# A change to a kernel

A Trainium2 kernel in raw Bass. Each change is traced through the code before it is run; then its result is given, and at the end why.

## The inputs

From the reference program:

~~~python
D_MODEL = 1024
BATCH = 1
SEQ = 256
DEPTH = 2
CHUNK = 64
HEAD_DIM = 64
ATTN_WIDTH = D_MODEL // 2
RWKV_WIDTH = D_MODEL - ATTN_WIDTH
N_Q_HEADS = ATTN_WIDTH // HEAD_DIM
N_KV_HEADS = 2
GQA_GROUP = N_Q_HEADS // N_KV_HEADS
KV_WIDTH = N_KV_HEADS * HEAD_DIM
WINDOW = 128
WINDOW_CHUNKS = WINDOW // CHUNK
N_RWKV_HEADS = RWKV_WIDTH // HEAD_DIM
DECAY_LORA = max(32, int(round(1.8 * D_MODEL ** 0.5 / 32)) * 32)
AAA_LORA = max(32, int(round(1.8 * D_MODEL ** 0.5 / 32)) * 32)
GATE_LORA = max(32, int(round(0.6 * D_MODEL ** 0.8 / 32)) * 32)
RWKV_LNX_EPS = 64e-5
PEER_HEADS = 8
PEER_TOPK = 16
N_SUBKEYS = 128
N_EXPERTS = N_SUBKEYS * N_SUBKEYS
PEER_HALF = 128
PEER_TOKEN_BLOCK = 128
PLE_DIM = 256
NORM_EPS = 1e-6
NEG_INF = -1e30
OFF_Q = 0
OFF_K = OFF_Q + ATTN_WIDTH
OFF_V = OFF_K + KV_WIDTH
OFF_RWKV = OFF_V + KV_WIDTH
RWKV_IN = 3 * RWKV_WIDTH + DECAY_LORA + AAA_LORA + GATE_LORA
IN_WIDTH = OFF_RWKV + RWKV_IN
kernel_name = "hybrid_swa_rwkv7_peer_block"
~~~

The reference program's inputs, by name, type and shape:

~~~text
x: float32 [1, 256, 1024]
p: float32 [2, 1, 256, 256]
norm_mix: float32 [2, 1024]
w_in: float32 [2, 1024, 2592]
b_in: float32 [2, 2592]
attn_sinks: float32 [2, 8]
attn_out_norm: float32 [2, 512]
rwkv_mu: float32 [2, 1824]
rwkv_w0: float32 [2, 512]
rwkv_w_up: float32 [2, 64, 512]
rwkv_a0: float32 [2, 512]
rwkv_a_up: float32 [2, 64, 512]
rwkv_g_up: float32 [2, 160, 512]
rwkv_k_k: float32 [2, 512]
rwkv_k_a: float32 [2, 512]
rwkv_r_k: float32 [2, 8, 64]
rwkv_lnx_w: float32 [2, 512]
rwkv_lnx_b: float32 [2, 512]
w_out: float32 [2, 1024, 1024]
norm_ffn: float32 [2, 1024]
peer_wq: float32 [2, 1024, 2048]
peer_keys: float32 [2, 2, 128, 128]
peer_u: float32 [2, 16384, 1024]
peer_v: float32 [2, 16384, 1024]
norm_ple: float32 [2, 1024]
ple_proj: float32 [2, 256, 1024]
ple_gate: float32 [2, 1024, 1024]
norm_final: float32 [1024]
~~~

## The kernel

This version passes the check below. Parts that the changes do not touch are left out, as marked.

~~~python
from contextlib import ExitStack
import numpy as np
import concourse.bass as bass
from concourse import mybir
F32 = mybir.dt.float32
F32R = mybir.dt.float32r
F16 = mybir.dt.float16
U32 = mybir.dt.uint32
ALU = mybir.AluOpType
ACT = mybir.ActivationFunctionType
AX = mybir.AxisListType
P = 128
DEPTH, SEQ, D = 2, 256, 1024
TB = SEQ // P
KT = D // P
CHUNK, HD, NH, NKV = 64, 64, 8, 2
NCHUNK = SEQ // CHUNK
EPS, LNX_EPS = 1e-6, 64e-5
EXP_MINUS_HALF = float(np.exp(-0.5))
SLOPES = [float(2.0 ** (-8.0 * (h + 1) / NH)) for h in range(NH)]
RW_TILES, IN_TILES = 15, 21
QKV_TILES, T_K, T_V = 6, 4, 5
T_LORA, T_GATE = 12, 13
PH, TOPK, NSUB = 8, 16, 128
HC = 2 * PH
SLOTS = PH * TOPK
STARTS, WIDTHS = (0, 48, 80), (48, 32, 48)
NQ, WIDEST = len(WIDTHS), max(WIDTHS)
HELD = WIDTHS[0] + WIDTHS[1]
JOINT = NSUB - HELD
GROUP = 8
NGROUPS = SEQ // GROUP
REP = 8
GATE_UP = 2.0 ** 15
A_EXP, A_TOP, A_LOOP = 32, 44, 48
RING, SLABW = 4, 2048
S_IN, S_LORA, S_OUT, S_WQ, S_PEER, S_PLE, S_LAST, S_ALL = 0, 11, 12, 16, 24, 152, 156, 160
S_UV, S_VV = S_PEER + HELD // 2, S_PEER + HELD // 2 + JOINT
DEEP = 4
N_PRE, N_ALL = 45, 311
WQ_DVE = 4
N_EARLY = N_PRE - (HC - WQ_DVE)
POOL_WQ = HC - WQ_DVE
POOL_U = A_LOOP
POOL_ALL = POOL_WQ + POOL_U
DVE_U, DVE_V, DVE_ALL = HELD - POOL_U, 2 * NSUB - HELD, N_ALL - POOL_ALL
C_UV, C_VV = HELD, HELD + 2 * JOINT
C_GMIX, C_GFFN, C_GPLE, C_BIN, C_MU = 0, 8, 16, 24, 45
C_W0, C_A0, C_KK, C_KA, C_RK, C_LNW, C_LNB, C_AN, C_SINK, C_KEYS = 60, 64, 68, 72, 76, 80, 84, 88, 92, 100
NVEC = C_KEYS + 2 * NSUB
K_ID, K_ONES, K_PMASK, K_LMASK, K_EYE, K_RESET, K_DIST0, K_DIST1, K_IOTA, K_IOTA16 = 0, 128, 256, 384, 768, 832, 1088, 1216, 1472, 1600
NCONST = 1616
LEVELS = 6
PT_BANKS, AOT_BANKS = (3, 0, 1, 2, 3, 0), (2, 3)
def fills(layer, n):
    per_layer = S_ALL // RING - (1 if n % RING else 0)
    return layer * per_layer + n // RING + 1
def place_of(s):
    return s % HELD
def half(c):
    return slice(64 * c, 64 * c + 64)
def side(h, c):
    return (c + h) % 2
def skewed(h):
    return h // 2 if h % 2 == 0 else (h // 2 + 2) % 4
TOK_BANKS = (0, 4, 6)
PROD_BANKS = (0, 1, 2, 3, 4, 5, 6, 7)
SCAN_ORDER = (0, 1, 2, 3, 5, 4, 7, 6)
B_SA, B_Y, B_RHS, B_ST = 0, 2, 4, 6
def two_groups(g):
    order = []
    for i in range(4):
        order += [(4 * g + i, 0), (4 * g + 4 + i, 1)]
    for i in range(4):
        order += [(4 * g + i, 1), (4 * g + 4 + i, 0)]
    return order
class Tile:
    def __init__(self, layer, slab, half, count, low, by_pool):
        self.layer, self.slab, self.half, self.count, self.low, self.by_pool = layer, slab, half, count, low, by_pool
def projection_tile(layer, stage, k):
    slab, first = {"in": (S_IN, 0), "out": (S_OUT, IN_TILES), "wq": (S_WQ, IN_TILES + KT), "ple": (S_PLE, N_PRE)}[stage]
    peer = stage == "ple"
    by_pool = stage == "wq" and k >= WQ_DVE
    low = layer * POOL_ALL + k - WQ_DVE if by_pool else layer * DVE_ALL + first + k + (DVE_U + DVE_V - POOL_WQ) * peer
    return Tile(layer, slab + k // 2, k % 2, layer * N_ALL + first + k + 2 * NSUB * peer, low, by_pool)
def hybrid_encoder(nc, x, w_slabs, peer_slabs, vecs, consts, p_t, g_final, out):
    with ExitStack() as ctx:
        def sem(name):
            return ctx.enter_context(nc.semaphore(name))
        first = (nc.sbuf_base + 31) // 32 * 8
        def place(name, at, shape, dt=F32):
            return nc.alloc_sbuf_tensor_at(name, [P] + shape, dt, offset=4 * (first + at))
        xres = place("xres", 0, [TB, D])
        hTh = place("hTh", 2048, [KT, SEQ], F32R)
        hTl = place("hTl", 4096, [KT, SEQ], F32R)
        ring = place("ring", 6144, [RING, SLABW])
        cst = place("cst", 14336, [NCONST])
        gate_sum = place("gate_sum", 16016, [WIDTHS[1], GROUP])
        vec = place("vec", 16400, [DEPTH, NVEC])
        pTh = place("pTh", 17120, [DEPTH, 2, SEQ], F32R)
        pTl = place("pTl", 18144, [DEPTH, 2, SEQ], F32R)
        stat = place("stat", 19168, [256])
        M = 19424
        high = place("high", M, [DEEP, D], F32R)
        low = place("low", M + DEEP * D, [DEEP, D], F32R)
        R = M + 8192
        zeros = place("zeros", R + 25088, [P])
        iota_half = place("iota_half", R + 25216, [NSUB], F16)
        praw = place("praw", R + 24064, [DEPTH, 2, SEQ])
        xn = place("xn", R, [TB, D])
        gfin = place("gfin", R + 6144, [D])
# ... lines 112 to 126 left out
        PX = (place("PX0", M + 4096, [TB * NH, CHUNK]), place("PX1", M + 7168, [TB * NH, CHUNK]))
        X = place("X", R + 9216, [TB * NH, CHUNK])
        XS = place("XS", R + 10240, [TB * NH, CHUNK])
        XT = place("XT", R + 21504, [TB * NH, CHUNK])
# ... lines 131 to 150 left out
        ST = place("ST", R + 20480, [2, 4, HD])
# ... lines 152 to 155 left out
        GA = place("GA", R, [HELD, SEQ])
        WH = place("WH", R + 20480, [2, SEQ], F32R)
        WL = place("WL", R + 20992, [2, SEQ], F32R)
# ... lines 159 to 179 left out
        PS = ctx.enter_context(nc.psum_tensor("PS", [P, 8, 512], F32))
# ... lines 181 to 197 left out
        filled = [sem(f"filled{i}") for i in range(RING)]
        part_hi, low_dve, low_pool, part_used = (sem(n) for n in ("part_hi", "low_dve", "low_pool", "part_used"))
        zeros_made = sem("zeros_made")
        sumsq, rms, xn_ready, xT_ps, hT_hi, hT_lo = (sem(n) for n in ("sumsq", "rms", "xn_ready", "xT_ps", "hT_hi", "hT_lo"))
        x_ready, out_ps, gate_ps = (sem(n) for n in ("x_ready", "out_ps", "gate_ps"))
        bq_ready, in_evac, r_mixed, r_scaled, mixed = (sem(n) for n in ("bq_ready", "in_evac", "r_mixed", "r_scaled", "mixed"))
        vtA_ps, vtA_ready, sc_ps, lg_made, nm_ready, p_ready = (sem(n) for n in ("vtA_ps", "vtA_ready", "sc_ps", "lg_made", "nm_ready", "p_ready"))
        pT_ps, pT_ready, pv_ps, ao_ready, ao_ssq, ao_ms, ao_rms, ao_normed, aoT_ps, yTa_hi, yTa_ready = (
            sem(n) for n in ("pT_ps", "pT_ready", "pv_ps", "ao_ready", "ao_ssq", "ao_ms", "ao_rms", "ao_normed", "aoT_ps", "yTa_hi", "yTa_ready"))
        lora_in, lora_ps, gates_ready, g_ready = (sem(n) for n in ("lora_in", "lora_ps", "gates_ready", "g_ready"))
        kk_ready = sem("kk_ready")
        sqk_ready, kss_ps, kss_max, knorm, rn_ps, csum_ready, decay_ready = (
            sem(n) for n in ("sqk_ready", "kss_ps", "kss_max", "knorm", "rn_ps", "csum_ready", "decay_ready"))
        rk_ready, bonus_ps, bonus_ready, bkt_ready, tok_ps, tok_ready = (
            sem(n) for n in ("rk_ready", "bonus_ps", "bonus_ready", "bkt_ready", "tok_ps", "tok_ready"))
        prod_ps, prod_ready, prod_raw, kprod_ready, m_ps, xm_ready, px_ready, xpt_ps, x_ps, x_made, xs_ps, xs_made = (
            sem(n) for n in ("prod_ps", "prod_ready", "prod_raw", "kprod_ready", "m_ps", "xm_ready", "px_ready", "xpt_ps", "x_ps", "x_made", "xs_ps", "xs_made"))
        rhs_ps, rhs_ready, sa_ps, sa_ready, y_ps, y_ready, st_ps, st_ready, wend_ready = (
            sem(n) for n in ("rhs_ps", "rhs_ready", "sa_ps", "sa_ready", "y_ps", "y_ready", "st_ps", "st_ready", "wend_ready"))
        yc_ready, ysq_ready, yv_ready, ystd, yn_ready, yT_ps, yg_ready, yTr_hi, yTr_ready = (
            sem(n) for n in ("yc_ready", "ysq_ready", "yv_ready", "ystd", "yn_ready", "yT_ps", "yg_ready", "yTr_hi", "yTr_ready"))
        q_ready, psc_ps, psc_ready = (sem(n) for n in ("q_ready", "psc_ps", "psc_ready"))
        bd_ready, bexp_ready, slot_ready, slot_ps, slot_T = (sem(n) for n in ("bd_ready", "bexp_ready", "slot_ready", "slot_ps", "slot_T"))
        parts_made, repeated = sem("parts_made"), sem("repeated")
        is_i2_made, hots_made, spread_ps, gates_summed, gated = (sem(n) for n in ("is_i2_made", "hots_made", "spread_ps", "gates_summed", "gated"))
        ga_ready, w_hi, w_lo, peer_ps = (sem(n) for n in ("ga_ready", "w_hi", "w_lo", "peer_ps"))
        sgm_ready, ple_sum = (sem(n) for n in ("sgm_ready", "ple_sum"))
        out_ready, out_done = sem("out_ready"), sem("out_done")
        dve_step, act_step, pool_step = sem("dve_step"), sem("act_step"), sem("pool_step")
        block = ctx.enter_context(nc.Block())
        def raw(slab, part):
            return ring[:, slab % RING, part * D:(part + 1) * D]
        c0 = [N_ALL * L + N_PRE for L in range(DEPTH)]
# ... lines 231 to 234 left out
        def _(sp):
# ... lines 236 to 238 left out
            def load(layer, n, src):
                sp.dma_start(ring[:, n % RING, :], src).then_inc(filled[n % RING], 16)
            def wait_free(L, n):
# ... lines 242 to 246 left out
                elif before < S_LORA:
                    sp.wait_ge(low_dve, projection_tile(Lb, "in", min(2 * before + 1, IN_TILES - 1)).low + 1)
                elif before < S_WQ:
                    sp.wait_ge(low_dve, projection_tile(Lb, "out", 2 * (before - S_OUT) + 1).low + 1)
                elif before < S_PEER:
                    tile = projection_tile(Lb, "wq", 2 * (before - S_WQ) + 1)
                    sp.wait_ge(low_pool if tile.by_pool else low_dve, tile.low + 1)
                elif before >= S_PLE:
                    sp.wait_ge(low_dve, projection_tile(Lb, "ple", 2 * (before - S_PLE) + 1).low + 1)
                else:
                    sp.wait_ge(low_dve, v0[L] + DVE_V - 2 * (S_PLE - 1 - before))
            for L in range(DEPTH):
# ... lines 259 to 279 left out
                with sp.Fori(0, (S_PLE - S_VV) // RING - 1) as i:
                    for j in range(RING):
                        sp.wait_ge(low_dve, v0[L] + 2 * JOINT + 2 * (RING * i + j) + 2)
                        load(L, j, peer_slabs[L, RING * i + (j + S_VV - S_PEER + RING)])
                for n in range(S_PLE, S_LAST + 1):
# ... lines 285 to 298 left out
            def link(ins):
                steps[0] += 1
                ins.then_inc(pool_step, 1)
                pool.wait_ge(pool_step, steps[0])
            def norm(r):
                for tb in range(TB):
                    pool.wait_ge(sumsq, TB * r + tb + 1)
                    link(pool.tensor_scalar(rstd[:, tb:tb + 1], ssq[:, tb:tb + 1], EPS, None, ALU.add))
                    pool.tensor_tensor(rstd[:, tb:tb + 1], rstd[:, tb:tb + 1], minus_half, ALU.pow).then_inc(rms, 1)
# ... lines 308 to 326 left out
                def split_tile(half, place, count, j):
                    pool.wait_ge(part_hi, count + 1)
                    b = (c0[L] + j) % DEEP
                    pool.tensor_tensor(low[:, b], ring[:, place, half * D:(half + 1) * D], high[:, b].bitcast(F32), ALU.subtract).then_inc(low_pool, 1)
# ... lines 331 to 336 left out
        def _(act):
            steps = [0]
            def link(ins):
                steps[0] += 1
                ins.then_inc(act_step, 1)
                act.wait_ge(act_step, steps[0])
            def split(tile):
                if tile.count >= DEEP:
                    act.wait_ge(part_used, tile.count - DEEP + 1)
                act.wait_ge(filled[tile.slab % RING], 16 * fills(tile.layer, tile.slab))
                act.copy(high[:, tile.count % DEEP], raw(tile.slab, tile.half)).then_inc(part_hi, 1)
# ... lines 348 to 361 left out
            for L in range(DEPTH):
                V = vec[:, L]
                def early():
                    if L:
                        for k in range(1, 3):
                            split(projection_tile(L, "in", k))
                    else:
                        split(projection_tile(L, "in", 0))
                        act.wait_ge(in_v, 16)
# ... lines 371 to 376 left out
                def exps(tb):
                    act.wait_ge(nm_ready, TB * L + tb + 1)
                    lg = lg1 if tb else lg0
                    for h in range(NH):
                        c = tb * NH + h
                        act.activation(lg[:, h], lg[:, h], ACT.Exp, bias=anm[:, c:c + 1], accum_out=arow[:, c:c + 1])
                    act.activation(asink[:, tb * NH:(tb + 1) * NH], asink[:, tb * NH:(tb + 1) * NH], ACT.Exp).then_inc(p_ready, 1)
                def evacuate_pT(n):
                    act.wait_ge(pT_ps, 6 * L + n + 1)
                    src = PS[:, PT_BANKS[n]]
                    if n < 2:
                        act.copy(PT0[:, 4 * n:4 * n + 4], src.rearrange("p (a b) -> p a b", a=4)).then_inc(pT_ready, 1)
                    else:
                        act.copy(PT1[:, 2 * (n - 2):2 * (n - 1)], src.rearrange("p (a c b) -> p a c b", a=2, c=2)).then_inc(pT_ready, 1)
# ... lines 391 to 449 left out
                def token_order(n):
                    act.wait_ge(tok_ps, 2 * (3 * L + n + 1))
                    act.copy((vtok, btok, ktok)[n][:], PS[:, TOK_BANKS[n]:TOK_BANKS[n] + 2]).then_inc(tok_ready, 1)
# ... lines 453 to 463 left out
                def second_copies(n0):
                    act.wait_ge(xs_ps, n0 + 2)
                    act.copy(pair(XS, 0), PS[:, 4:6, 0:4 * CHUNK]).then_inc(xs_made, 2)
                for lv in range(LEVELS - 1):
                    n0 = 4 * ((LEVELS - 1) * L + lv)
                    for g in (0, 2):
                        act.wait_ge(x_ps, n0 + g + 2)
                        act.copy(pair(X, g), PS[:, g:g + 2, 0:4 * CHUNK]).then_inc(x_made, 2)
                        if g == 0:
                            second_copies(n0)
# ... lines 474 to 477 left out
                def square(c):
                    act.wait_ge(yc_ready, NCHUNK * L + c + 1)
                    act.activation(quarter(ysq, c), quarter(yc, c), ACT.Square, scale=HD ** -0.5).then_inc(ysq_ready, 1)
                def root(c):
                    act.wait_ge(yv_ready, NCHUNK * L + c + 1)
                    act.activation(gvar[:, 4 * c:4 * c + 4], gvar[:, 4 * c:4 * c + 4], ACT.Sqrt).then_inc(ystd, 1)
# ... lines 484 to 495 left out
                for n in range(2):
                    split(projection_tile(L, "out", 4 + n))
                    act.wait_ge(yg_ready, 2 * L + n + 1)
                    act.copy(hTh[:, 4 + 2 * n:6 + 2 * n], ytmp[:, 2 * n:2 * n + 2]).then_inc(yTr_hi, 1)
                for k in range(6, KT):
                    split(projection_tile(L, "out", k))
                for k in range(2):
                    split(projection_tile(L, "wq", k))
                def rest():
                    for k in range(2, 4):
                        split(projection_tile(L, "wq", k))
                norm(3 * L + 1, V[:, C_GFFN:C_GFFN + KT], rest)
                act.activation(stat[:, 152:153], minus_half, ACT.Gelu)
                def split_tile(count, j, place, half, fill):
                    act.wait_ge(part_used, c0[L] + count - DEEP + 1)
                    act.wait_ge(filled[place], fill)
                    act.copy(high[:, (c0[L] + j) % DEEP], ring[:, place, half * D:(half + 1) * D]).then_inc(part_hi, 1)
                def split_u(i, j):
                    split_tile(8 * i + j, j, j // 2 % RING, j % 2, 16 * fills(L, S_PEER + j // 2) + 16 * i)
                def scores_out(m):
                    act.wait_ge(psc_ps, HC * L + m + 1)
                    act.copy(sc[:, :, m], PS[:, m % 4, 0:SEQ].rearrange("p (a b) -> p a b", a=TB)).then_inc(psc_ready, 1)
                for m in range(HC):
                    tile = projection_tile(L, "wq", m)
                    act.wait_ge(part_used, tile.count + 1)
                    act.copy(qT[:, m], PS[:, 4 + m % 4, 0:SEQ]).then_inc(q_ready, 1)
                    if m + 4 < HC:
# ... lines 523 to 527 left out
                scores_out(HC - 1)
                def gelu(place, j):
                    act.activation(GA[:, bass.ds(place, 1)], PS[:, 6 + j % 2:7 + j % 2, 0:SEQ], ACT.Gelu).then_inc(ga_ready, 1)
                def split_uv(i, j, v):
                    split_tile(2 * RING * i + (C_UV + 2 * j + v), 2 * j + v, j % RING, v, 16 * fills(L, S_UV + j) + 16 * i)
                def split_vv(i, j):
                    split_tile(8 * i + (C_VV + j), j, j // 2 % RING, j % 2, 16 * fills(L, S_VV + j // 2) + 16 * i)
                def split_w(s, place, j, v_before):
                    act.wait_ge(part_used, c0[L] + 1 + v_before)
                    act.copy(WH[:, j % 2:j % 2 + 1], GA[:, bass.ds(place, 1)]).then_inc(w_hi, 1)
                g0 = NGROUPS * NQ * L
                def repeat(g, group, b):
                    if L or not isinstance(g, int) or g > 1:
                        act.wait_ge(hots_made, g0 - 1 + g)
                    tokens = bass.ds(GROUP * group, GROUP)
                    act.copy(repeats[:, b], decoded[:, :, tokens].unsqueeze(3).broadcast_to([P, 4, GROUP, REP])).then_inc(repeated, 1)
# ... lines 544 to 555 left out
                        act.wait_ge(bd_ready, TB * (L + 1))
                        act.activation(slot[:, 2], slot[:, 2], ACT.Exp).then_inc(bexp_ready, 1)
                    if e == A_TOP:
                        act.wait_ge(parts_made, L + 1)
                        repeat(0, 0, 0)
                        repeat(1, 1, 1)
                for e in range(A_LOOP, HELD):
                    if e < HELD - 4:
                        split_u((e + DEEP) // 8, (e + DEEP) % 8)
                    else:
                        split_uv(0, (e - HELD + 4) // 2, (e - HELD + 4) % 2)
                    gelu(e, e)
                    repeat(e - A_LOOP + 2, (e - A_LOOP + 2) % NGROUPS, e % 2)
                act.wait_ge(gated, NGROUPS * (NQ * L + 1))
                split_w(0, 0, 0, 0)
                def step(i, j, s, spreading=True):
                    act.wait_ge(w_lo, NSUB * L + 1 + s)
                    split_uv(i, j + 2, 0)
                    gelu(s, j)
                    split_w(s + 1, s + 1, j + 1, C_UV + 2 * s - 1)
                    split_uv(i, j + 2, 1)
                    if spreading:
                        repeat(s + (NGROUPS + 2), (s + 2) % NGROUPS if isinstance(s, int) else s + 2, j % 2)
                with act.Fori(0, NGROUPS // RING - 1) as i:
                    for j in range(RING):
                        step(i, j, RING * i + j)
                for s in range(NGROUPS - RING, JOINT - 2):
                    step(s // RING, s % RING, s, s < NGROUPS)
                for s in range(JOINT - 2, JOINT):
                    act.wait_ge(w_lo, NSUB * L + 1 + s)
                    act.wait_ge(part_used, c0[L] + C_UV + 2 * s + 1)
                    gelu(s, s)
                    if s + 1 == STARTS[1]:
                        act.wait_ge(gated, NGROUPS * (NQ * L + 2))
                    split_w(s + 1, s + 1, s + 1, C_UV + 2 * s - 1)
                    for n in ((0,), (1, 2))[s - JOINT + 2]:
                        split_vv(0, n)
                def late(n, i, j, place, more=True, again=False):
                    split_w(n, place, j + 1, C_VV - 1 + n)
                    if more:
                        split_vv(i, j + 3)
                    if again:
                        repeat(n + (2 * NGROUPS + 2), n + 2, j % 2)
                with act.Fori(0, NGROUPS // 8 - 1) as i:
                    for j in range(8):
                        late(8 * i + j, i, j, 8 * i + (j + JOINT + 1), again=True)
                for n in range(NGROUPS - 8, NGROUPS):
# ... lines 603 to 613 left out
                for k in range(KT):
                    act.wait_ge(xT_ps, 4 * (3 * L + 2) + k // 2 + 1)
                    act.activation(hTh[:, k], PS[:, k // 2, (k % 2) * SEQ:(k % 2 + 1) * SEQ], ACT.Identity, scale=V[:, C_GPLE + k:C_GPLE + k + 1]).then_inc(hT_hi, 1)
                norm(3 * L + 2, None)
                for k in range(5, 10):
                    split(projection_tile(L, "ple", k))
                act.activation(ahead, minus_half, ACT.Sigmoid)
                for n in range(4):
# ... lines 622 to 625 left out
                    else:
                        act.wait_ge(part_used, projection_tile(L, "ple", KT + 1).count + 1)
                    act.wait_ge(rms, TB * (3 * L + 2) + n // 2 + 1)
                    act.activation(sgm[:, n // 2, (n % 2) * 512:(n % 2 + 1) * 512], PS[:, n], ACT.Sigmoid, scale=rstd[:, n // 2:n // 2 + 1]).then_inc(sgm_ready, 1)
            norm(3 * DEPTH, None)
        @block.vector
        def _(dve):
            steps = [0]
            def link(ins):
                steps[0] += 1
                ins.then_inc(dve_step, 1)
                dve.wait_ge(dve_step, steps[0])
            def split(tile):
                dve.wait_ge(part_hi, tile.count + 1)
                b = tile.count % DEEP
                dve.tensor_tensor(low[:, b], raw(tile.slab, tile.half), high[:, b].bitcast(F32), ALU.subtract).then_inc(low_dve, 1)
            def norm(r, gain, meanwhile=None):
                for tb in range(TB):
                    dve.wait_ge(rms, TB * r + tb + 1)
                    dve.tensor_scalar(xn[:, tb], xres[:, tb], rstd[:, tb:tb + 1], None, ALU.mult).then_inc(xn_ready, 1)
                if meanwhile:
                    meanwhile()
                transposed_lows(r, gain)
            def transposed_lows(r, gain):
                for k in range(KT):
                    dve.wait_ge(hT_hi, KT * r + k // 2 * 2 + 2)
                    dve.scalar_tensor_tensor(hTl[:, k], PS[:, k // 2, (k % 2) * SEQ:(k % 2 + 1) * SEQ], gain[:, k:k + 1],
                                             hTh[:, k].bitcast(F32), ALU.mult, ALU.subtract).then_inc(hT_lo, 1)
            def bc(col, n):
                return col.unsqueeze(2).broadcast_to([P, col.shape[1], n])
            for L in range(DEPTH):
                V = vec[:, L]
                def early():
                    if L:
                        split(projection_tile(L, "in", 1))
                    else:
                        split(projection_tile(L, "in", 0))
                        dve.wait_ge(in_v, 16)
# ... lines 664 to 676 left out
                def logits(tb, h0, h1, banks):
                    nk = P * (tb + 1)
                    dist = cst[:, K_DIST1:K_DIST1 + nk] if tb else cst[:, K_DIST0:K_DIST0 + nk]
                    for h in range(h0, h1):
                        at, per = (h - h0) * nk, 512 // nk
                        src = PS[:, banks[(h - h0) // per], at % 512:at % 512 + nk]
                        ins = dve.scalar_tensor_tensor((lg1 if tb else lg0)[:, h], dist, -SLOPES[h], src, ALU.mult, ALU.add)
                    ins.then_inc(lg_made, 1)
                def maxima(tb):
                    c = slice(tb * NH, (tb + 1) * NH)
                    link(dve.tensor_reduce(amax[:, c], (lg1 if tb else lg0)[:], AX.X, ALU.max))
                    link(dve.tensor_tensor(amax[:, c], amax[:, c], sinks, ALU.max))
                    dve.tensor_scalar(anm[:, c], amax[:, c], -1.0, None, ALU.mult)
                    dve.tensor_tensor(asink[:, c], sinks, amax[:, c], ALU.subtract).then_inc(nm_ready, 1)
# ... lines 691 to 774 left out
                def product(n):
                    dve.wait_ge(prod_ps, 8 * L + n + 1)
                    s, q = 8 * (n // 2 % 2) + n % 2, n // 4
                    dve.tensor_tensor(prods[:, s:s + 7:2, 2 * q:2 * q + 2].rearrange("p s j b -> p s (j b)"),
                                      PS[:, PROD_BANKS[n]].rearrange("p (s b) -> p s b", s=4), pm, ALU.mult).then_inc(prod_ready, 1)
# ... lines 780 to 794 left out
                def second_copies(lv):
                    dve.wait_ge(xs_ps, 4 * ((LEVELS - 1) * L + lv) + 4)
                    dve.tensor_copy(pair(XS, 2), PS[:, 6:8, 0:4 * CHUNK]).then_inc(xs_made, 2)
# ... lines 798 to 891 left out
                def split_tile(count, j, place, half):
                    dve.wait_ge(part_hi, c0[L] + 1 + count)
                    b = (c0[L] + j) % DEEP
                    dve.tensor_tensor(low[:, b], ring[:, place, half * D:(half + 1) * D], high[:, b].bitcast(F32), ALU.subtract).then_inc(low_dve, 1)
                def top16(rows, values, vals, idx):
                    first, second = slice(0, 8), slice(8, 16)
# ... lines 898 to 942 left out
                def one_hots(g, b, chunk):
                    if L or not isinstance(g, int) or g > 1:
                        dve.wait_ge(spread_ps, g0 - 1 + g)
                    dve.wait_ge(repeated, g0 + 1 + g)
                    start, width = STARTS[chunk], WIDTHS[chunk]
                    iotas = iota_half[:].rearrange("p (a c) -> p a c", c=REP)
                    dve.tensor_tensor(is_i2[:, b, :, 0:width].rearrange("p t (a c) -> p t a c", c=REP),
                                      iotas[:, start // REP:(start + width) // REP].unsqueeze(1).broadcast_to([P, GROUP, width // REP, REP]),
                                      repeats[:, b, 1].unsqueeze(2).broadcast_to([P, GROUP, width // REP, REP]), ALU.is_equal).then_inc(is_i2_made, 1)
                    dve.tensor_tensor(hot1[:, b].rearrange("p t (a c) -> p t a c", c=REP),
                                      iotas.unsqueeze(1).broadcast_to([P, GROUP, NSUB // REP, REP]),
                                      repeats[:, b, 0].unsqueeze(2).broadcast_to([P, GROUP, NSUB // REP, REP]), ALU.is_equal)
                    dve.wait_ge(is_i2_made, g0 + 1 + g)
                    dve.tensor_tensor(hot2[:, b, :, :, 0:width].rearrange("p q t (a c) -> p q t a c", c=REP),
                                      is_i2[:, b, :, 0:width].rearrange("p t (a c) -> p t a c", c=REP).unsqueeze(1).broadcast_to([P, 2, GROUP, width // REP, REP]),
                                      repeats[:, b, 2:4].unsqueeze(3).broadcast_to([P, 2, GROUP, width // REP, REP]), ALU.mult).then_inc(hots_made, 1)
                def apply_gates(g, group, b, chunk):
                    start, width = place_of(STARTS[chunk]), WIDTHS[chunk]
                    acts = GA[:, start:start + width, bass.ds(GROUP * group, GROUP)]
                    if chunk == 1:
                        dve.wait_ge(gates_summed, NGROUPS * (L - 1) + 1 + g)
                        dve.scalar_tensor_tensor(acts, acts, 1 / GATE_UP, gate_sum[:], ALU.mult, ALU.mult).then_inc(gated, 1)
                    else:
                        dve.wait_ge(spread_ps, g0 + 1 + g)
                        dve.scalar_tensor_tensor(acts, acts, 1 / GATE_UP, PS[:, 4 + b, 0:GROUP * width].rearrange("p (t i) -> p i t", t=GROUP), ALU.mult, ALU.mult).then_inc(gated, 1)
                def sum_gates(g, b):
                    dve.wait_ge(spread_ps, g0 + 1 + g)
                    dve.tensor_reduce(gate_sum[:], PS[:, 4 + b].rearrange("p (t q i) -> p i t q", t=GROUP, q=2), AX.X, ALU.add).then_inc(gates_summed, 1)
                def split_w(s, place, j):
                    dve.wait_ge(w_hi, NSUB * L + 1 + s)
                    dve.tensor_tensor(WL[:, j % 2:j % 2 + 1], GA[:, bass.ds(place, 1)], WH[:, j % 2:j % 2 + 1].bitcast(F32), ALU.subtract).then_inc(w_lo, 1)
                def split_uv(s, j, v):
                    split_tile(2 * s + (C_UV + v), 2 * j + v, j % RING, v)
                def split_vv(n, j):
                    split_tile(n + C_VV, j, j // 2 % RING, j % 2)
                def split_u(e):
                    split_tile(e, e, e // 2 % RING, e % 2)
                one_hots(0, 0, 0)
                for e in range(POOL_U, POOL_U + 2):
                    split_u(e)
                dve.wait_ge(ga_ready, NSUB * L + STARTS[1])
                def first_chunk(g, b, last=False):
                    one_hots(g + 1, (b + 1) % 2, int(last))
                    apply_gates(g, g, b, 0)
                for e in range(A_LOOP, HELD):
                    if e < HELD - 2:
                        split_u(e + 2)
                    first_chunk(e - A_LOOP, e % 2, e == HELD - 1)
                split_uv(0, 0, 0)
                split_uv(0, 0, 1)
                split_w(0, 0, 0)
                def step(s, j, group, chunk, last=False):
                    one_hots(s + (NGROUPS + 1), (j + 1) % 2, chunk + last)
                    split_uv(s + 1, j + 1, 0)
                    sum_gates(s + NGROUPS, j % 2)
                    split_uv(s + 1, j + 1, 1)
                    apply_gates(s + NGROUPS, group, j % 2, chunk)
                    split_w(s + 1, s + 1, j + 1)
                dve.wait_ge(ga_ready, NSUB * L + STARTS[2])
                with dve.Fori(0, NGROUPS // RING - 1) as i:
                    for j in range(RING):
                        step(RING * i + j, j, RING * i + j, 1)
                for s in range(NGROUPS - RING, NGROUPS):
                    step(s, s % RING, s, 1, s == NGROUPS - 1)
                for s in range(NGROUPS, JOINT - 1):
                    split_uv(s + 1, s % RING + 1, 0)
                    split_uv(s + 1, s % RING + 1, 1)
                    split_w(s + 1, s + 1, s + 1)
                split_vv(0, 0)
                split_w(JOINT, JOINT, JOINT)
                dve.wait_ge(ga_ready, NSUB * (L + 1))
                def last_chunk(n, j, place, last=False):
                    split_vv(n + 1, j + 1)
                    if not last:
                        one_hots(n + (2 * NGROUPS + 1), (j + 1) % 2, 2)
                    apply_gates(n + 2 * NGROUPS, n, j % 2, 2)
                    split_w(n + (JOINT + 1), place, j + 1)
                with dve.Fori(0, NGROUPS // 8 - 1) as i:
                    for j in range(8):
                        last_chunk(8 * i + j, j, 8 * i + (j + JOINT + 1))
                for j in range(8):
                    n = NGROUPS - 8 + j
                    last_chunk(n, j, place_of(n + JOINT + 1), j == 7)
                with dve.Fori(NGROUPS // 8, HELD // 8 - 1) as i:
                    for j in range(8):
# ... lines 1028 to 1060 left out
        def _(pe):
# ... lines 1062 to 1075 left out
            def keep_warm(bank, n):
                for _ in range(n):
                    mm(PS[:, bank].rearrange("p (a b) -> p a b", a=4), nil, nil512, start=True, stop=True)
            def channel_rows(tile, dst, norm=None):
                pe.wait_ge(low_pool if tile.by_pool else low_dve, tile.low + 1)
                b, n = tile.count % DEEP, 0
                for k in range(KT):
                    if norm is not None:
                        pe.wait_ge(hT_lo, KT * norm + k + 1)
                    ks = slice(k * P, (k + 1) * P)
                    for w, h in ((high, hTh), (high, hTl), (low, hTh)):
                        ins = mm(dst, w[:, b, ks], h[:, k], start=n == 0, stop=n == 3 * KT - 1)
                        n += 1
                ins.then_inc(part_used, 1)
            def token_rows(L, stage, k0, hi, lo, ktiles, bank0, norm=None, first=True, last=True):
                for k in range(ktiles):
                    tile = projection_tile(L, stage, k0 + k)
                    pe.wait_ge(low_dve, tile.low + 1)
                    if norm is not None:
                        pe.wait_ge(hT_lo, KT * (norm + 1))
                    b = tile.count % DEEP
                    for tb in range(TB):
                        for c, (h, w) in enumerate(((hi, high), (hi, low), (lo, high))):
                            for s in range(2):
                                ins = mm(PS[:, bank0 + 2 * tb + s], h[:, k, tb * P:(tb + 1) * P], w[:, b, s * 512:(s + 1) * 512],
                                         start=first and k == 0 and c == 0, stop=last and k == ktiles - 1 and c == 2)
                    ins.then_inc(part_used, 1)
            def block_after_block(L, stage, k0, hi, lo, done):
                tiles = [projection_tile(L, stage, k0 + k) for k in range(2)]
                pe.wait_ge(low_dve, tiles[1].low + 1)
                for n in range(4):
                    rows, cols = slice(n // 2 * P, (n // 2 + 1) * P), slice(n % 2 * 512, (n % 2 + 1) * 512)
# ... lines 1108 to 1119 left out
            for L in range(DEPTH):
                V = vec[:, L]
                norm(3 * L)
                def scores(tb, h0, h1, banks):
                    nk = P * (tb + 1)
                    for h in range(h0, h1):
                        r = slice(64 * (h // 4), 64 * (h // 4) + 64)
                        at, per = (h - h0) * nk, 512 // nk
                        ins = mm(PS[:, banks[(h - h0) // per], at % 512:at % 512 + nk], aT[r, h % 4, tb * P:(tb + 1) * P], aT[r, T_K, 0:nk],
                                 start=True, stop=True)
                    ins.then_inc(sc_ps, 1)
# ... lines 1131 to 1204 left out
                def gate_products(t):
                    for n in range(2):
                        at = 512 * (n + 1) + t * P
                        ins = mm(PS[:, 2 + t // 2, (t % 2) * SEQ:(t % 2 + 1) * SEQ], w[:, at:at + P], xg_s[:, n], start=n == 0, stop=n == 1)
                    if t == 3:
                        ins.then_inc(lora_ps, 1)
# ... lines 1211 to 1221 left out
                def token_order(n, src):
                    for c in range(NCHUNK):
                        for h in range(NH):
                            o, r = c // 2 * 256 + h // 2 * HD, half(h % 2)
                            ins = mm(PS[half(side(h, c)), TOK_BANKS[n] + h % 2, o:o + HD], src[r, h // 2, 64 * c:64 * c + 64], ident[r, r], start=True, stop=True)
                            if c == NCHUNK - 1 and h >= NH - 2:
                                ins.then_inc(tok_ps, 1)
# ... lines 1229 to 1238 left out
                def chunk_products(q, u):
                    for i in range(4):
                        for odd, c in ((0, 0), (1, 0), (0, 1), (1, 1)):
                            h, r = 2 * i + odd, half(odd)
                            ins = mm(PS[half(side(h, c)), PROD_BANKS[4 * q + 2 * u + odd], i * P:(i + 1) * P],
                                     (bt, kt)[q][r, i, u * P + 64 * c:u * P + 64 * c + 64], ar[r, i, u, :, half(c)], start=True, stop=True)
                            if i == 3 and c == 1:
                                ins.then_inc(prod_ps, 1)
# ... lines 1247 to 1257 left out
                def columns(s):
                    return slice(CHUNK * (s % 4), CHUNK * (s % 4 + 1))
                def scan(bank, c, left, right, start, stop, done=None):
                    for n, h in enumerate(SCAN_ORDER):
                        o = (skewed(h) % 2) * HD
                        out = half(h % 2) if bank == B_ST else half(side(h, c))
                        ins = mm(PS[out, bank + skewed(h) // 2, o:o + HD], left(h), right(h), start=start and h // 2 % 2 == 0, stop=stop,
                                 skip_group_check=True)
                        if done is not None and n >= 6:
                            ins.then_inc(done, 1)
# ... lines 1268 to 1273 left out
                def values(c):
                    scan(B_RHS, c, product(2, c), token(vtok, c), True, c == 0, None if c else rhs_ps)
                def new_state(c):
                    scan(B_ST, c, token(ktok, c), token(vtok, c), True, False)
                ends_group = lambda g, s, c: (s, c) in ((4 * g + 3, 1), (4 * g + 7, 0))
                x0 = 4 * (LEVELS - 1) * L
                def level_product(i):
                    for g in (0, 2):
                        pe.wait_ge(x_made, 4 * i + (x0 + g + 2))
                        mm(PS[:, g, 0:CHUNK], nil, nil[:, 0:CHUNK], start=True, stop=True)
                        for s, c in two_groups(g):
                            ins = mm(PS[half(1 - c), s // 4, columns(s)], Mone[half(c), s], X[half(c), s], start=True, stop=True)
                            if ends_group(g, s, c):
                                ins.then_inc(m_ps, 1)
                for g in (0, 2):
                    pe.wait_ge(prod_raw, 4 * L + g + 2)
                    pe.wait_ge(xm_ready, 8 * L + g + 2)
                    for s, c in two_groups(g):
                        ins = mm(PS[half(c), s // 4, columns(s)], XT[half(c), s], ident[half(c), half(c)], start=True, stop=True)
                        if ends_group(g, s, c):
                            ins.then_inc(x_ps, 1)
                        ins = mm(PS[half(1 - c), 4 + s // 4, columns(s)], ident[half(c), half(c)], XT[half(c), s], start=True, stop=True)
                        if ends_group(g, s, c):
                            ins.then_inc(xs_ps, 1)
                with pe.Fori(0, LEVELS - 2) as i:
                    level_product(i)
                    for g in (0, 2):
                        pe.wait_ge(px_ready, 4 * i + (x0 + g + 2))
                        mm(PS[:, g, 0:CHUNK], nil, nil[:, 0:CHUNK], start=True, stop=True)
                        for s, c in two_groups(g):
                            o = half(1 - c)
                            ins = mm(PS[half(c), s // 4, columns(s)], XS[o, s], PX[L][o, s], start=True, stop=True)
                            if ends_group(g, s, c):
                                ins.then_inc(x_ps, 1)
                            ins = mm(PS[o, 4 + s // 4, columns(s)], PX[L][o, s], XS[o, s], start=True, stop=True)
                            if ends_group(g, s, c):
                                ins.then_inc(xs_ps, 1)
                level_product(LEVELS - 2)
                pe.wait_ge(prod_ready, 4 * (L + 1))
                pe.wait_ge(kprod_ready, 2 * (L + 1))
                pe.wait_ge(xs_made, x0 + 4 * (LEVELS - 1))
                values(0)
                new_state(0)
                for g in (0, 2):
                    pe.wait_ge(px_ready, x0 + 4 * (LEVELS - 2) + g + 2)
                    for s, c in two_groups(g):
                        ins = mm(PS[half(c), s // 4, columns(s)], PX[L][half(1 - c), s], XS[half(1 - c), s], start=True, stop=True)
                        if ends_group(g, s, c):
                            ins.then_inc(xpt_ps, 1)
                pe.wait_ge(xm_ready, 8 * (L + 1))
                for c in range(NCHUNK):
                    if c:
# ... lines 1326 to 1340 left out
                def transpose_y(tb, done=None):
                    pe.wait_ge(yn_ready, NCHUNK * L + 2 * tb + 2)
                    for h in (0, 2, 4, 6, 1, 3, 5, 7):
                        for c in (2 * tb, 2 * tb + 1):
                            r, t = half(side(h, c)), h // 2
                            o = (c % 2) * 256 + skewed(h) * HD
                            ins = mm(PS[half(h % 2), 4 + c % 2, t * P + tb * CHUNK:t * P + (tb + 1) * CHUNK], yc[r, tb, o:o + HD], ident[r, r], start=True, stop=True)
                            if done is not None and h == 7:
                                ins.then_inc(done, 1)
# ... lines 1350 to 1360 left out
                def key_scores(m):
                    pe.wait_ge(q_ready, HC * L + m + 1)
                    if m >= 4:
                        pe.wait_ge(psc_ready, HC * L + m - 3)
                    keys = V[:, C_KEYS + (m % 2) * NSUB:C_KEYS + (m % 2 + 1) * NSUB]
                    for tb in range(TB):
                        ins = mm(PS[:, m % 4, tb * P:(tb + 1) * P], qT[:, m, tb * P:(tb + 1) * P], keys, start=True, stop=True)
                    ins.then_inc(psc_ps, 1)
# ... lines 1369 to 1374 left out
                key_scores(HC - 1)
                pe.wait_ge(psc_ready, HC * (L + 1))
                for n in range(4):
                    mm(PS[:, n].rearrange("p (a b) -> p a b", a=4), nil, nil512, start=True, stop=False, skip_group_check=True)
                g0 = NGROUPS * NQ * L
                def hidden(e, j, b, second=False, by_dve=False):
                    if second:
                        pe.wait_ge(low_dve, v0[L] + 1 + 2 * (e - HELD))
                    elif by_dve:
                        pe.wait_ge(low_dve, d0[L] + 1 + (e - POOL_U))
                    else:
                        pe.wait_ge(low_pool, u0[L] + 1 + e)
                    if L or not isinstance(e, int) or e > 1:
                        pe.wait_ge(ga_ready, NSUB * L - 1 + e)
                    b, n = (c0[L] + b) % DEEP, 0
                    for k in range(KT):
                        ks = slice(k * P, (k + 1) * P)
                        for u, h in ((high, hTh), (high, hTl), (low, hTh)):
                            ins = mm(PS[:, 6 + j % 2, 0:SEQ], u[:, b, ks], h[:, k], start=n == 0, stop=n == 3 * KT - 1)
                            n += 1
                    ins.then_inc(part_used, 1)
                def spread(g, b, chunk):
                    width = WIDTHS[chunk]
                    pe.wait_ge(hots_made, g0 + 1 + g)
                    if L or not isinstance(g, int) or g > 1:
                        pe.wait_ge(gated, g0 - 1 + g)
                    for t in range(GROUP):
                        if chunk == 1:
                            at = 2 * t * width
                            ins = mm(PS[:, 4 + b, at:at + 2 * width], hot1[:, b, t], hot2[:, b, :, t, 0:width], start=True, stop=True)
                            continue
# ... lines 1406 to 1408 left out
                def spend(e, j, b, low_sem, low_count):
                    pe.wait_ge(low_sem, low_count)
                    pe.wait_ge(w_lo, NSUB * L + 1 + e)
                    b = (c0[L] + b) % DEEP
                    for tb in range(TB):
                        for w, v in ((WH, high), (WH, low), (WL, high)):
                            for s in range(2):
                                ins = mm(PS[:, 2 * tb + s], w[:, j % 2, tb * P:(tb + 1) * P], v[:, b, s * 512:(s + 1) * 512],
                                         start=False, stop=False, skip_group_check=True)
                    ins.then_inc(part_used, 1)
                for e in range(4):
                    hidden(e, e, e)
# ... lines 1421 to 1492 left out
def lay_out(a):
    f = np.float32
    A, RW = 768, 1824
    w_in, b_in = np.asarray(a["w_in"]), np.asarray(a["b_in"])
    q_order = np.concatenate([np.concatenate([np.arange(HD) + HD * t, np.arange(HD) + HD * (t + 4)]) for t in range(4)])
    def in_tiles(m):
        pad = np.zeros(m.shape[:-1] + (RW_TILES * P - RW,), f)
        return np.concatenate([m[..., q_order], m[..., 512:A], m[..., A:A + RW], pad], -1)
    def column_slabs(w):
        n = w.shape[1] // P
        s = w.reshape(KT, P, n, P).transpose(2, 1, 0, 3).reshape(n, P, D)
        if n % 2:
            s = np.concatenate([s, np.zeros((1, P, D), f)])
        return s.reshape(-1, 2, P, D).transpose(0, 2, 1, 3).reshape(-1, P, SLABW)
    def row_slabs(w):
        return w.reshape(-1, 2, P, D).transpose(0, 2, 1, 3).reshape(-1, P, SLABW)
    def cols(v):
        return v.reshape(-1, P).T
    slabs, vecs, peer = [], [], []
    for L in range(DEPTH):
# ... lines 1513 to 1538 left out
def kernel(**inputs):
# ... lines 1540 to 1543 left out
    for name, v in lay_out(inputs).items():
        v = np.ascontiguousarray(v)
        arrays[f"in_{name}"] = v
        args.append(nc.dram_tensor(f"in_{name}", v.shape, mybir.dt.from_np(v.dtype), kind="ExternalInput").ap())
    out = nc.dram_tensor("out", (P, TB, D), F32, kind="ExternalOutput").ap()
# ... lines 1549 to 1552 left out
~~~

## The check

Each version is built for the chip and then run in the instruction-level simulator with its race detector on. The run must end, and the outputs must be finite and agree with the reference within bounds. A version can fail by a data race, a semaphore race, a deadlock, NaN or inf, wrong values, a read of memory that it has not written, or a refusal by the build. The simulator fills memory that was never written with NaN and refuses most reads of bytes that still belong to an earlier tile.

## Change 1, to the kernel above

~~~diff
--- before.py
+++ after.py
@@ -91,8 +91,8 @@
         def place(name, at, shape, dt=F32):
             return nc.alloc_sbuf_tensor_at(name, [P] + shape, dt, offset=4 * (first + at))
         xres = place("xres", 0, [TB, D])
-        hTh = place("hTh", 2048, [KT, SEQ], F32R)
-        hTl = place("hTl", 4096, [KT, SEQ], F32R)
+        hT = place("hT", 2048, [2, KT, SEQ], F32R)
+        hTh, hTl = hT[:, 0], hT[:, 1]
         ring = place("ring", 6144, [RING, SLABW])
         cst = place("cst", 14336, [NCONST])
         gate_sum = place("gate_sum", 16016, [WIDTHS[1], GROUP])
@@ -210,8 +210,8 @@
             sem(n) for n in ("sqk_ready", "kss_ps", "kss_max", "knorm", "rn_ps", "csum_ready", "decay_ready"))
         rk_ready, bonus_ps, bonus_ready, bkt_ready, tok_ps, tok_ready = (
             sem(n) for n in ("rk_ready", "bonus_ps", "bonus_ready", "bkt_ready", "tok_ps", "tok_ready"))
-        prod_ps, prod_ready, prod_raw, kprod_ready, m_ps, xm_ready, px_ready, xpt_ps, x_ps, x_made, xs_ps, xs_made = (
-            sem(n) for n in ("prod_ps", "prod_ready", "prod_raw", "kprod_ready", "m_ps", "xm_ready", "px_ready", "xpt_ps", "x_ps", "x_made", "xs_ps", "xs_made"))
+        h_summed, prod_ps, prod_ready, prod_raw, kprod_ready, m_ps, xm_ready, px_ready, xpt_ps, x_ps, x_made, xs_ps, xs_made = (
+            sem(n) for n in ("h_summed", "prod_ps", "prod_ready", "prod_raw", "kprod_ready", "m_ps", "xm_ready", "px_ready", "xpt_ps", "x_ps", "x_made", "xs_ps", "xs_made"))
         rhs_ps, rhs_ready, sa_ps, sa_ready, y_ps, y_ready, st_ps, st_ready, wend_ready = (
             sem(n) for n in ("rhs_ps", "rhs_ready", "sa_ps", "sa_ready", "y_ps", "y_ready", "st_ps", "st_ready", "wend_ready"))
         yc_ready, ysq_ready, yv_ready, ystd, yn_ready, yT_ps, yg_ready, yTr_hi, yTr_ready = (
@@ -568,12 +568,15 @@
                     repeat(e - A_LOOP + 2, (e - A_LOOP + 2) % NGROUPS, e % 2)
                 act.wait_ge(gated, NGROUPS * (NQ * L + 1))
                 split_w(0, 0, 0, 0)
+                def gelu_sum(s):
+                    act.activation(GA[:, bass.ds(s, 1)], GA[:, bass.ds(s, 1)], ACT.Gelu).then_inc(ga_ready, 1)
                 def step(i, j, s, spreading=True):
                     act.wait_ge(w_lo, NSUB * L + 1 + s)
                     split_uv(i, j + 2, 0)
-                    gelu(s, j)
                     split_w(s + 1, s + 1, j + 1, C_UV + 2 * s - 1)
+                    act.wait_ge(h_summed, JOINT * L + 1 + s)
                     split_uv(i, j + 2, 1)
+                    gelu_sum(s)
                     if spreading:
                         repeat(s + (NGROUPS + 2), (s + 2) % NGROUPS if isinstance(s, int) else s + 2, j % 2)
                 with act.Fori(0, NGROUPS // RING - 1) as i:
@@ -583,8 +586,8 @@
                     step(s // RING, s % RING, s, s < NGROUPS)
                 for s in range(JOINT - 2, JOINT):
                     act.wait_ge(w_lo, NSUB * L + 1 + s)
-                    act.wait_ge(part_used, c0[L] + C_UV + 2 * s + 1)
-                    gelu(s, s)
+                    act.wait_ge(h_summed, JOINT * L + 1 + s)
+                    gelu_sum(s)
                     if s + 1 == STARTS[1]:
                         act.wait_ge(gated, NGROUPS * (NQ * L + 2))
                     split_w(s + 1, s + 1, s + 1, C_UV + 2 * s - 1)
@@ -991,12 +994,18 @@
                 split_uv(0, 0, 0)
                 split_uv(0, 0, 1)
                 split_w(0, 0, 0)
+                def sum_hidden(s, j):
+                    dve.tensor_reduce(GA[:, bass.ds(s, 1)].rearrange("p a b -> p (a b)"), PS[:, 6 + j % 2].rearrange("p (q i) -> p i q", q=2),
+                                      AX.X, ALU.add).then_inc(h_summed, 1)
                 def step(s, j, group, chunk, last=False):
                     one_hots(s + (NGROUPS + 1), (j + 1) % 2, chunk + last)
                     split_uv(s + 1, j + 1, 0)
                     sum_gates(s + NGROUPS, j % 2)
                     split_uv(s + 1, j + 1, 1)
+                    dve.wait_ge(part_used, c0[L] + (C_UV + 1) + 2 * s)
+                    dve.wait_ge(w_lo, NSUB * L + 1 + s)
                     apply_gates(s + NGROUPS, group, j % 2, chunk)
+                    sum_hidden(s, j)
                     split_w(s + 1, s + 1, j + 1)
                 dve.wait_ge(ga_ready, NSUB * L + STARTS[2])
                 with dve.Fori(0, NGROUPS // RING - 1) as i:
@@ -1006,9 +1015,15 @@
                     step(s, s % RING, s, 1, s == NGROUPS - 1)
                 for s in range(NGROUPS, JOINT - 1):
                     split_uv(s + 1, s % RING + 1, 0)
+                    dve.wait_ge(part_used, c0[L] + (C_UV + 1) + 2 * s)
+                    dve.wait_ge(w_lo, NSUB * L + 1 + s)
                     split_uv(s + 1, s % RING + 1, 1)
+                    sum_hidden(s, s)
                     split_w(s + 1, s + 1, s + 1)
+                dve.wait_ge(part_used, c0[L] + (C_UV + 1) + 2 * (JOINT - 1))
+                dve.wait_ge(w_lo, NSUB * L + JOINT)
                 split_vv(0, 0)
+                sum_hidden(JOINT - 1, JOINT - 1)
                 split_w(JOINT, JOINT, JOINT)
                 dve.wait_ge(ga_ready, NSUB * (L + 1))
                 def last_chunk(n, j, place, last=False):
@@ -1387,6 +1402,17 @@
                     if L or not isinstance(e, int) or e > 1:
                         pe.wait_ge(ga_ready, NSUB * L - 1 + e)
                     b, n = (c0[L] + b) % DEEP, 0
+                    if second:
+                        for k in range(KT):
+                            ks = slice(k * P, (k + 1) * P)
+                            if k:
+                                mm(PS[:, 6 + j % 2, 0:SEQ], low[:, b, ks], hTh[:, k], start=False, stop=False, skip_group_check=True)
+                            ins = mm(PS[:, 6 + j % 2].rearrange("p (a b) -> p a b", a=2), high[:, b, ks], hT[:, :, k],
+                                     start=k == 0, stop=k == KT - 1, skip_group_check=True)
+                            if k == 0:
+                                mm(PS[:, 6 + j % 2, 0:SEQ], low[:, b, ks], hTh[:, k], start=False, stop=False, skip_group_check=True)
+                        ins.then_inc(part_used, 1)
+                        return
                     for k in range(KT):
                         ks = slice(k * P, (k + 1) * P)
                         for u, h in ((high, hTh), (high, hTl), (low, hTh)):
~~~

### Trace

1. The hunks.
- Allocation: `hTh` and `hTl` become views of one tensor `hT`, shape [P, 2, 8, 256], at word 2048.
- New semaphore `h_summed`.
- ACT: new `gelu_sum(s)`, an in-place Gelu on `GA[:, s]` that increments `ga_ready`. `step` drops `gelu(s, j)`, waits on `h_summed` after `split_w`, and runs `gelu_sum` after the second `split_uv`.
- ACT tail (s = 46, 47): the `part_used` wait becomes an `h_summed` wait, and `gelu` becomes `gelu_sum`.
- DVE: new `sum_hidden` reduces PSUM bank `6 + j % 2` into `GA[:, s]`. `step` gains waits on `part_used` and `w_lo`.
- DVE middle loop and tail: the same waits, plus `sum_hidden`.
- PE `hidden(second=True)`: new matmul sequence into the whole of bank `6 + j % 2`.

2. Layout. `hT` covers words 2048 to 6144, with `hTl` at 2048 + 8·256 = 4096, so the addresses are unchanged. The writers `act.copy(hTh[...])` and `scalar_tensor_tensor(hTl[:, k]...)` now write through views of `hT`, so `hT[:, :, k]` reads bytes written under its own name. That operand is [P, 2, 256] with step 2048: 512 columns, one fp32 bank.

3. Constants. HELD = 80, JOINT = 48, C_UV = 80, C_VV = 176, NGROUPS = 32. Tile c0+80+2s is the u tile of expert 80+s, and c0+81+2s is the v tile spent for s. Counts below are relative to c0[L], NSUB·L and JOINT·L. The PE call order (lines 1421 to 1492) is left out. `part_used` counts tiles in order, which gives hidden(80+s) → 81+2s and spend(s) → 82+2s.

4. Accumulation. At k = 0 the high matmul has `start=True` and writes all 512 columns on 128 partitions. The Trainium skill, "PSUM — Partial Sum Buffer", states that such a matmul clears the bank's bits and sets those it writes, and that later matmuls add where bits are set. The low matmul then adds to columns 0:256. For k = 1..7, low·hTh adds to 0:256 and high·[hTh|hTl] adds to both halves. The half 0:256 holds high·hTh + low·hTh and the half 256:512 holds high·hTl. Their sum is the three terms of the old loop.

5. Is `ins` the last matmul? At k = 7 the low matmul is issued first and `ins` is the high one. The same page says matmuls complete in program order, so `part_used` fires after all writes to the bank.

6. The reduce. `"p (q i) -> p i q", q=2` gives [P, 256, 2], reduced on X to [P, 256], which matches `GA[:, s]`. It has one PSUM input and an fp32 SBUF output on VectorE, which is legal. The parity of j equals the parity of s in the RING loop, and `sum_hidden(s, s)` uses s directly. This is the bank the old `gelu(s, j)` read.

7. Does `sum_hidden(s)` wait for the matmuls? `dve.wait_ge(part_used, c0[L] + (C_UV + 1) + 2 * s)` needs 81 at s = 0, 143 at s = 31 and 175 at s = 47. Each is the count reached by hidden(80+s), so the read follows the write.

8. Bank reuse. hidden(80+s) waits `ga_ready >= NSUB*L - 1 + e` = 79+s. `gelu_sum(s')` raises `ga_ready` to 81+s', so 79+s is `gelu_sum(s-2)`. That follows `h_summed >= 1+(s-2)`, the reduce that read the same bank. For s = 0 and 1 the counts 79 and 80 are the old gelus of e = 78 and 79. After the change ACT no longer reads banks 6 and 7 in this phase, so DVE is their only reader.

9. Overwriting `GA[:, s]`. Its earlier users include ACT `split_w` for place s, DVE `split_w(s)`, and chunk-0 `apply_gates`.
- `dve.wait_ge(w_lo, NSUB * L + 1 + s)` waits for DVE `split_w(s)` to complete. That instruction waited `w_hi >= 1+s`, which covers the ACT copy.
- For s < 48 the ACT copy followed `gated >= 32`, which covers chunk 0.
- `apply_gates` in `step` touches `GA[:, 48:80]`, disjoint from s ≤ 31.
- `h_summed` totals 32 + 15 + 1 = 48 = JOINT per layer.

10. Later users of `GA[:, s]`. Chunk 2 gates places `place_of(80)` = 0 to 47 after `dve.wait_ge(ga_ready, NSUB * (L + 1))`, which is 80 + 48 = 128, reached by `gelu_sum(47)`.

11. The removed `gelu` in ACT `step` carried no wait of its own. Does `split_uv(i, j+2, 1)` keep its guard? It is tile 85+2s and `split_tile` waits `part_used >= 82+2s` itself, so nothing is lost. The wait removed from the tail is replaced by `h_summed`, which implies `part_used >= 81+2s` through step 7.

12. Deadlock, ACT at trip s.
- `w_lo >= 1+s` comes from DVE trip s-1.
- Tile 84+2s needs `part_used >= 81+2s`.
- `split_w(s+1)` needs `part_used >= 80+2s`.
- `h_summed >= 1+s` comes from DVE trip s.

13. Deadlock, what DVE trip s needs before its reduce.
- `one_hots(s+33)` needs `repeated >= s+34`. ACT trip s-1 issues `repeat(s+33)`, which is increment s+34. For s = 0 it is e = 79's `repeat(33)`.
- `split_uv(s+1, ·, 0/1)` needs `part_hi >= 83+2s` and `84+2s`, which are tiles 82+2s and 83+2s from ACT trip s-1.
- `sum_gates` needs PE spread(s+32), whose printed waits are `hots_made >= s+33` (DVE trip s-1) and `gated >= s+31` (trip s-2).
- hidden(80+s) needs the low of tile 80+2s (DVE trip s-1) and `gelu_sum(s-2)`.
None of these needs anything from ACT trip s. DVE's closing `split_w(s+1)` needs `w_hi >= 2+s`, which ACT issues before its `h_summed` wait, so that pair cannot lock.

14. After the wait, ACT needs spend(s), which waits on the low of tile 81+2s and `w_lo >= 1+s`, both from DVE trip s-1. `repeat(s+34)` needs `hots_made >= s+33`, also earlier. Where PE places spread relative to hidden is left out. A spread(s+33) placed before spend(s) needs only `one_hots(s+33)` and `gated >= s+32`, both issued before the reduce of trip s.

15. Middle loop, s = 32..46. The `part_used` wait now stands before `split_uv(s+1, ·, 1)`. hidden(80+s) does not need that low, and spend(s-1) needs lows from trip s-2. At s = 45 ACT makes tiles 174 and 175, which DVE trip 46 consumes.

16. Tail. DVE waits `part_used >= 175` and `w_lo >= 48`, then `split_vv(0, 0)` needs `part_hi >= 177`. ACT's `split_vv(0, 0)` comes in its s = 46 trip after `h_summed >= 47`, raised in DVE trip 46, and it needs `part_used >= 173`. ACT s = 47 then gets `h_summed >= 48` from `sum_hidden(47, 47)`. Its `split_w(48)` raises `w_hi` to 49 for DVE `split_w(JOINT, ...)`. The chain is open at every link.

17. Neighbours on DVE. `apply_gates`, `sum_hidden` and `split_w(s+1)` touch `gate_sum` with `GA[48:80]`, `GA[s]`, and `GA[s+1]` with `WL`. They share no written bytes at s ≤ 31. In the middle loop s = 46 writes place 46 and reads place 47.

18. Weighing. No fault follows from the printed lines. The riskiest new access is the VectorE write of `GA[:, s]` from the PSUM bank. It is closed by the `part_used` and `w_lo` waits, and the bank's reuse is closed by `pe.wait_ge(ga_ready, NSUB * L - 1 + e)`. The remaining doubt lies in the unprinted PE order and in the build's handling of the 512-column strided float32r operand, on which the Trainium skill does not say more than the 512-column limit. The version is expected to pass.

Verdict before the run: it passes the check (chance of passing: 77 in 100).

### Result

The version passed the check. It also gave the right result on a Trainium2 chip.

## Why change 1 passed

A near version read memory that it had not written, or went out of bounds:

~~~text
RuntimeError: Attempt to read data for sbuf tensor hT_52 (id: 9) accessed memory that's potentially conflicting with
  - hTh_50 (line 92, 
~~~

From that version to this one (the hunks that bear on the fault; 5 others are left out):

~~~diff
--- before.py
+++ after.py
@@ -92,7 +92,6 @@
             return nc.alloc_sbuf_tensor_at(name, [P] + shape, dt, offset=4 * (first + at))
         xres = place("xres", 0, [TB, D])
-        hTh = place("hTh", 2048, [KT, SEQ], F32R)
-        hTl = place("hTl", 4096, [KT, SEQ], F32R)
         hT = place("hT", 2048, [2, KT, SEQ], F32R)
+        hTh, hTl = hT[:, 0], hT[:, 1]
         ring = place("ring", 6144, [RING, SLABW])
         cst = place("cst", 14336, [NCONST])
~~~

The change could most easily have broken at the new matmul operand `hT[:, :, k]`, which reads both halves of the split activations at once. The line that keeps it right is `hTh, hTl = hT[:, 0], hT[:, 1]`. Every write to `hTh` and `hTl`, such as `act.copy(hTh[:, 4 + 2 * n:6 + 2 * n], ...)` and `dve.scalar_tensor_tensor(hTl[:, k], ...)`, then lands in `hT` itself. `hT` spans words 2048 to 6144, with `hTl` at 2048 + 8·256 = 4096, as before.

The near version kept `place("hTh", 2048, ...)` and `place("hTl", 4096, ...)` as separate tensors under `hT`. No printed line wrote under the name `hT`. The message names the pair: a read of `hT_52` "potentially conflicting with" `hTh_50`. The reader is likely the matmul in `hidden`. The rule comes from the message and the check: the simulator refuses most reads of bytes that still belong to another tensor. The addresses coincide, so a chip would likely have read the intended values (not run).

The other risk is `sum_hidden` writing `GA[:, s]` from bank `6 + j % 2`. `part_used` at 81 + 2s orders it after the matmuls, `w_lo` at 1 + s after the last read of that place, and `pe.wait_ge(ga_ready, NSUB * L - 1 + e)` guards reuse of the bank.

The trace in hindsight. Step 2 decided it: "`hT[:, :, k]` reads bytes written under its own name", the point on which the near version failed. Steps 7 to 9 closed the ordering.

Step 3 inferred the `part_used` counts 81+2s and 82+2s with the PE call order left out, and steps 7, 11 to 16 rest on that inference. Step 14 considered one placement of `spread` in the same unprinted lines. The result settles both doubts of step 18: the unprinted PE order does not lock, and the build accepts the 512-column strided float32r operand, which also gave the right result on the chip.

To carry over. When a change adds a tensor placed over the addresses of existing tensors so that one operand spans them, check that the old names become views of the new tensor, so that its bytes are written under the name that reads them.
